# A change to a kernel

A Trainium2 kernel in Tile. Each change is traced through the code before it is run; then its result is given, and at the end why.

## The inputs

From the reference program:

~~~python
D_MODEL = 1024
BATCH = 1
SEQ = 128
DEPTH = 2
DEC_BATCH = 1
DEC_SEQ = 512
PAST_LEN = 256
GRID_W = 64
MIX_W = D_MODEL // 2
N_RET_HEADS = 4
RET_DK = MIX_W // N_RET_HEADS
RET_DV = MIX_W // N_RET_HEADS
RET_CHUNK = 128
SSM_CH = MIX_W
SSM_GROUP = 16
SSM_GROUPS = SSM_CH // SSM_GROUP
SSM_STATE = 64
NA_HEADS = 8
NA_HEAD_DIM = MIX_W // NA_HEADS
NA_KR = 8
NA_KW = 16
N_BRANCH = 3
D_FF = ((8 * D_MODEL // 3 + 127) // 128) * 128
ROPE_BASE = 10000.0
LN_EPS = 1e-5
NEG_INF = -1e30
DEEPNORM_ALPHA = (2 * DEPTH) ** 0.25
DEEPNORM_BETA = (8 * DEPTH) ** -0.25
IN_SPLITS = (MIX_W, MIX_W, MIX_W, MIX_W, SSM_CH, MIX_W, MIX_W, MIX_W, N_BRANCH * D_MODEL)
IN_COLS = sum(IN_SPLITS)
kernel_name = 'hybrid_diffusion_retention_s5_natten_step'
~~~

The reference program's inputs, by name, type and shape:

~~~text
x_prompt: float32 [1, 128, 1024]
x_sample: float32 [1, 512, 1024]
state_ret: float32 [1, 2, 2, 4, 128, 128]
state_ssm: float32 [1, 2, 2, 32, 64, 2]
cache_na_k: float32 [1, 2, 256, 8, 64]
cache_na_v: float32 [1, 2, 256, 8, 64]
c: float32 [1, 1024]
c_ctx: float32 [1024]
w_ada: float32 [2, 1024, 6144]
b_ada: float32 [2, 6144]
w_in: float32 [2, 1024, 7168]
ret_decay: float32 [2, 2, 4]
ssm_a_re: float32 [2, 2, 32, 64]
ssm_a_im: float32 [2, 2, 32, 64]
ssm_log_dt: float32 [2, 2, 32]
ssm_b_re: float32 [2, 32, 64, 16]
ssm_b_im: float32 [2, 32, 64, 16]
ssm_c_re: float32 [2, 2, 32, 16, 64]
ssm_c_im: float32 [2, 2, 32, 16, 64]
ssm_d: float32 [2, 512]
ssm_w_glu: float32 [2, 512, 512]
na_rpb: float32 [2, 8, 15, 31]
w_branch: float32 [2, 3, 512, 1024]
w_o: float32 [2, 1024, 1024]
ln1_g: float32 [2, 1024]
ln1_b: float32 [2, 1024]
w_up: float32 [2, 1024, 5632]
conv_w: float32 [2, 3, 5632]
conv_b: float32 [2, 5632]
w_down: float32 [2, 2816, 1024]
ln2_g: float32 [2, 1024]
ln2_b: float32 [2, 1024]
~~~

## The kernel

This version passes the check below. Parts that the changes do not touch are left out, as marked.

~~~python
import itertools
import math
from contextlib import ExitStack
import numpy as np
import concourse.bass as bass
import concourse.tile as tile
from concourse import mybir
from concourse._compat import with_exitstack
FT = mybir.dt.float32
FR = mybir.dt.float32r
I32 = mybir.dt.int32
AF = mybir.ActivationFunctionType
OP = mybir.AluOpType
AX = mybir.AxisListType
P = 128
D = 1024
DEPTH = 2
LP, LS = 128, 512
T = LP + LS
HALF = T // 2
NFF = 22
U = 642
GR = 32
NCH = T // 8
HC = NCH + 2
ALPHA = (2 * DEPTH) ** 0.25
EPS = 1e-5
NEG = -1e30
RI = ("re", "im")
# ... lines 30 to 37 stand in the diff
    def put(i, x):
        a[:, CO[i]:CO[i + 1]] = x.reshape(P, -1)
    p = np.arange(P)
    put(C_ID, np.eye(P, dtype=np.float32))
    sel = np.zeros((P, 2), np.float32)
# ... lines 43 to 45 left out
    put(C_SEL, sel)
    pos = np.arange(LS)
    freq = (np.float32(10000.0) ** (-np.arange(32, dtype=np.float32) / np.float32(32))).astype(np.float32)
    where = np.where((p // 64 == 0)[:, None], (pos // 64)[None], (pos % 64)[None]).astype(np.float32)
# ... lines 50 to 57 stand in the diff
    for ty, j in enumerate((0, 1, 3)):
        q = 16 * j + qc
        start = np.clip(q - 8, 0, 48)
        kc = min(max(16 * j - 8, 0), 32) + np.arange(32)
        ok = (kc[None] >= start[:, None]) & (kc[None] < start[:, None] + 16)
        mask[:, ty] = np.where(ok, 0.0, NEG)
    put(C_MASK, mask)
    put(C_I16, (np.arange(16)[None] == (p % 32)[:, None]).astype(np.float32))
    return a
class Kernel:
    def __init__(s, ctx, tc, A, O, dbg=None, layers=DEPTH):
        s.tc, s.nc, s.A, s.O, s.dbg, s.layers = tc, tc.nc, A, O, dbg, layers
# ... lines 70 to 75 left out
        s.ps = pool("pss", 4, space=bass.MemoryType.PSUM)
# ... lines 77 to 83 left out
    def unit(s, shape=None, dt=FT, base="u"):
        j = s.idle.pop(0)
        t = s.up.tile([P, U] if shape is None else shape, dt, name=s.name(base), tag=f"u{j}", bufs=1)
        s.place[t.name] = j
        return t
    def free(s, *tiles):
        for t in tiles:
            if isinstance(t, (list, tuple)):
                s.free(*t)
            else:
                s.idle.append(s.place.pop(t.name))
    def small(s, shape, base="s", bufs=2, dt=FT):
        return s.sp.tile(shape, dt, name=s.name(base), tag=f"{base}", bufs=bufs)
    def bank(s, shape=None, base="b"):
        j = s.idle_banks.pop(0)
        t = s.ps.tile([P, 512] if shape is None else shape, FT, name=s.name(base), tag=f"s{j}", bufs=1)
        s.banks[t.name] = j
        return t
    def drop(s, *tiles):
        for t in tiles:
            s.idle_banks.append(s.banks.pop(t.name))
# ... lines 105 to 107 left out
        if s.dbg is not None and name in s.dbg:
# ... lines 109 to 114 left out
    def project(s, ps, w, nk, x, spans, hs=(0, 1)):
        for k in range(nk):
            for part, (a, b) in enumerate(((0, 0), (0, 1), (1, 0))):
                for h in hs:
                    c0, n = spans[h]
                    s.nc.tensor.matmul(ps[h][:, :n], w[a][:, k], x[b][:, k, c0:c0 + n],
                                       start=(k == 0 and part == 0), stop=(k == nk - 1 and part == 2))
    def halves(s, slot, spans, own, behind):
        st = {}
        def first(tiles):
            st["w"] = [y.rearrange("p (k n) -> p k n", k=8) for y in tiles[0]]
            if own:
                st["ps"] = [s.bank() for _ in range(2)]
            else:
# ... lines 129 to 154 stand in the diff
        s.raw, s.done, s.nraw, s.nsplit = {}, {}, 0, 0
    def load_to(s, n):
        while s.nraw < min(n, len(s.slots), s.cap):
            ap, kind, w = s.slots[s.nraw]
# ... lines 159 to 162 left out
    def split_to(s, n):
        while s.nsplit < min(n, len(s.slots), s.cap):
# ... lines 165 to 170 left out
            else:
                hi = s.wp.tile([P, 1024], FR, name=s.name("hi"), tag="hi", bufs=NHL)
                lo = s.wp.tile([P, 1024], FR, name=s.name("lo"), tag="lo", bufs=NHL)
# ... lines 174 to 176 left out
    def run(s, units):
        s.plan(units)
        active, at, held = [], 0, 0
# ... lines 180 to 208 left out
        nc, A = s.nc, s.A
        c = lambda i: s.cst[:, CO[i]:CO[i + 1]]
        s.cst = s.cp.tile([P, CO[C_COS]], FT, name="cst", tag="cst")
        s.ident, s.sel, s.pcol, s.i16 = c(C_ID), c(C_SEL), c(C_PCOL), c(C_I16)
# ... lines 213 to 242 left out
    def ada_rows(s, l, m, i, last):
        def emit(tiles):
# ... lines 245 to 248 left out
            acc = s.small([P, 2, 2], "aacc", 3) if last else out
# ... lines 250 to 278 left out
    def ada_unit(s, n):
        nc, chunk = s.nc, s.chunk.pop(n)
        ps = s.bank()
# ... lines 282 to 286 left out
        st = s.unit([P, 512], base="ada")
# ... lines 288 to 297 left out
    def htiles(s, w):
        hi = s.cp.tile([P, 8, 644], FR, name=s.name("hth"), tag="hth")[:, :, :w]
        lo = s.cp.tile([P, 8, 644], FR, name=s.name("htl"), tag="htl")[:, :, :w]
        return hi, lo
    def scales(s, l, which, norm):
# ... lines 303 to 305 left out
        g, be = norm
# ... lines 307 to 310 left out
    def first_h(s, n):
# ... lines 312 to 316 left out
        for k in (2 * n, 2 * n + 1):
            x = s.first_x.pop(k)
            for j, (c0, c1) in enumerate(((0, LP), (LP, T))):
                y, a, b = x[:, c0:c1], fa[:, k % 2, j:j + 1], s.adac[0][:, k, j:j + 1]
                if k % 2:
                    nc.gpsimd.tensor_scalar(y, y, a, b, op0=OP.mult, op1=OP.add)
                else:
                    nc.scalar.activation(y, y, AF.Identity, scale=a, bias=b)
            hi, lo = s.hT[0][:, k], s.hT[1][:, k]
            nc.vector.tensor_copy(hi, x)
            nc.vector.tensor_tensor(lo, x, hi.bitcast(FT), op=OP.subtract)
            s.free(x)
    def hold(s, slots):
        def emit(tiles):
# ... lines 331 to 337 stand in the diff
            st = s.small([P, 2, 6], "bst", 4)
# ... lines 339 to 345 stand in the diff
            for x in s.x[t]:
# ... lines 347 to 353 stand in the diff
                    s.nc.scalar.activation(y, y, AF.Copy, scale=r)
                    s.nc.gpsimd.tensor_tensor(y, y, s.rows[1][i], op=OP.add)
                else:
                    V.scalar_tensor_tensor(y, y, r, s.rows[1][i], op0=OP.mult, op1=OP.add)
                o = s.O["y_prompt"][0] if t == 0 else s.O["y_sample"][0, 128 * (t - 1):128 * t]
                s.nc.sync.dma_start(o[:, 512 * i:512 * i + 512], y)
    def affine_rows(s, t, g, b, out):
# ... lines 361 to 380 stand in the diff
    def vec_rows(s, name, l):
        out = []
        for i in range(2):
            t = s.unit([P, 512], base=name)
            s.nc.sync.dma_start(t, bass.AP(tensor=s.A[name].tensor,
                                             offset=s.A[name].offset + l * D + 512 * i, ap=[[0, P], [1, 512]]))
            out.append(t)
        return out
    def vec_cols(s, name, l):
        t = s.small([P, 8], name + "c", 1)
# ... lines 391 to 425 left out
    def ret_prep(s, l):
        nc, V, G = s.nc, s.nc.vector, s.nc.gpsimd
# ... lines 428 to 430 left out
        lg = s.small([P, 8], "lg")
        u, z, z2 = (s.small([P, 8], f"lgt{i}", 1) for i in range(3))
        V.tensor_scalar(u, x, -1.0, None, op0=OP.mult)
        V.tensor_tensor(u, u, x, op=OP.min)
        nc.scalar.activation(u, u, AF.Exp)
        V.tensor_scalar(z, u, 2.0, None, op0=OP.add)
        V.reciprocal(z, z)
        V.tensor_tensor(z, z, u, op=OP.mult)
        V.tensor_tensor(z2, z, z, op=OP.mult)
# ... lines 440 to 443 left out
        V.tensor_tensor(u, u, z, op=OP.mult)
        V.tensor_scalar(x, x, 0.0, None, op0=OP.min)
        V.scalar_tensor_tensor(lg, u, -2.0, x, op0=OP.mult, op1=OP.add)
        nlg = s.small([P, 8], "nlg")
        V.tensor_scalar(nlg, lg, -1.0, None, op0=OP.mult)
        lnsc = s.small([P, 1], "lnsc")
        V.memset(lnsc, -0.5 * math.log(128.0))
        dec = s.small([P, 8], "pdec")
        for d in range(2):
# ... lines 453 to 564 stand in the diff
            V.bn_stats(st[:, t], ob[:, t])
        for t in range(5):
            V.bn_aggr(mv[:, t], st[:, t])
        s.rsqrt(rs, mv[:, :, 1], 5)
        for t in range(5):
            V.tensor_scalar(ob[:, t], ob[:, t], mv[:, t, 0:1], rs[:, t:t + 1], op0=OP.subtract, op1=OP.mult)
        yield
        p1, p2 = s.bank([P, 4, 128]), s.bank([P, 128])
        nc.tensor.transpose(p2, ob[:, 0], s.ident)
        for t in range(4):
            nc.tensor.transpose(p1[:, t], ob[:, t + 1], s.ident)
        r = s.unit([P, T], base="ro")
        nc.scalar.activation(r[:, :LP], p2, AF.Copy)
        nc.scalar.activation(r[:, LP:], p1.rearrange("p t n -> p (t n)"), AF.Copy)
# ... lines 579 to 589 stand in the diff
            t = s.unit([P, T], base="rgt")
            nc.scalar.activation(s.both(t), s.two(ps), AF.Tanh, scale=0.5)
            V.scalar_tensor_tensor(s.both(t), s.both(t), 1.0, s.two(ps), op0=OP.add, op1=OP.mult)
            r = s.rout[h]
            V.tensor_tensor(r, r, t, op=OP.mult)
            hi, lo = s.unit([P, T], FR, "rohi"), s.unit([P, T], FR, "rolo")
            nc.scalar.activation(hi, r, AF.Copy, scale=0.5)
            V.scalar_tensor_tensor(lo, r, 0.5, hi.bitcast(FT), op0=OP.mult, op1=OP.subtract)
            s.free(r, t)
            s.rout[h] = (hi, lo)
        return s.a_unit(s.A["w_in_a"][l, 44 + h], evac, **kw)
    def attention(s, l):
        nc, V, G = s.nc, s.nc.vector, s.nc.gpsimd
        for kt4 in range(4):
# ... lines 604 to 652 left out
            pt = s.bank([P, 128])
# ... lines 654 to 673 left out
            pt = s.bank([P, 2, 128])
# ... lines 675 to 681 left out
            po = s.bank([P, 128])
            for e in range(2):
                c0 = 128 * i + 64 * e
# ... lines 685 to 755 left out
        hi, lo = s.unit([P, T], FR, base + "hi"), s.unit([P, T], FR, base + "lo")
# ... lines 757 to 759 left out
        V = s.nc.vector
# ... lines 761 to 766 left out
        V.tensor_tensor(q, q, t, op=OP.mult)
        for _ in range(7):
            V.scalar_tensor_tensor(q, q, 2.0, q, op0=OP.add, op1=OP.mult)
    def cmul(s, E, o, x, y, tmp):
        E.tensor_tensor(o[0], x[0], y[0], op=OP.mult)
        E.tensor_tensor(tmp, x[1], y[1], op=OP.mult)
        E.tensor_tensor(o[0], o[0], tmp, op=OP.subtract)
        E.tensor_tensor(o[1], x[0], y[1], op=OP.mult)
        E.tensor_tensor(tmp, x[1], y[0], op=OP.mult)
        E.tensor_tensor(o[1], o[1], tmp, op=OP.add)
    @staticmethod
    def beside(a, b):
        for n, _ in enumerate(a):
# ... lines 780 to 795 left out
    def ssm_powers(s, l):
        nc, V, G, A = s.nc, s.nc.vector, s.nc.gpsimd, s.A
# ... lines 798 to 807 left out
        ab, e, inv, neg = sm("ab"), sm("e"), sm("inv"), sm("neg")
        V.tensor_scalar(lre, lre, -1e-4, None, op0=OP.min)
        V.scalar_tensor_tensor(ab, ldt, -1.0, ldt, op0=OP.mult, op1=OP.max)
        V.tensor_scalar(ab, ab, 80.0, None, op0=OP.min)
        s.expm1(e, ab, sh)
        V.tensor_scalar(e, e, 1.0, None, op0=OP.add)
        V.reciprocal(inv, e)
        V.tensor_scalar(neg, ldt, 0.0, None, op0=OP.is_lt)
        V.tensor_tensor(inv, inv, neg, op=OP.mult)
        V.tensor_scalar(neg, neg, -1.0, 1.0, op0=OP.mult, op1=OP.add)
        V.tensor_tensor(e, e, neg, op=OP.mult)
        V.tensor_tensor(e, e, inv, op=OP.add)
# ... lines 820 to 822 left out
        V.tensor_tensor(x, lre, e, op=OP.mult)
        V.tensor_scalar(x, x, -80.0, None, op0=OP.max)
        s.expm1(q, x, sh)
        V.tensor_tensor(th, lim, e, op=OP.mult)
        V.tensor_scalar(n, th, 1.0 / (2 * math.pi), None, op0=OP.mult)
        big = 1.5 * 2.0 ** 23
        V.tensor_scalar(n, n, big, None, op0=OP.add)
        V.tensor_scalar(n, n, -big, None, op0=OP.add)
        hi = 6.28125
# ... lines 832 to 836 left out
        nc.scalar.activation(s2, th, AF.Sin, scale=0.5)
# ... lines 838 to 840 left out
        V.tensor_tensor(cm, s2, s2, op=OP.mult)
# ... lines 842 to 858 left out
        V.tensor_tensor(d2, lre, lre, op=OP.mult)
        V.tensor_tensor(t2, lim, lim, op=OP.mult)
        V.tensor_tensor(d2, d2, t2, op=OP.add)
# ... lines 862 to 877 left out
        pt = [s.unit([P, 8, GR], base="pf") for _ in range(2)]
        tm = s.unit([P, 8, GR], base="pft")
# ... lines 880 to 884 left out
        for i in range(2):
# ... lines 886 to 888 left out
            st = s.unit([P, 2, 128], base="pdt")
# ... lines 890 to 902 left out
        dc = s.small([P, 8], "sp_dc", 1)
# ... lines 904 to 908 left out
        td = s.dp.tile([GR, 32, 240], FT, name=s.name("td"), tag=f"td{l}")
        md = s.dp.tile([P, GR, P], FT, name=s.name("md"), tag=f"md{l}")
        s.ssm[l].update(ed=ed, gd=gd, md=md, td=td, f=f, px=px2, dc=dc, pd=pd)
# ... lines 912 to 918 stand in the diff
            pm = [s.unit([P, 4, 2, 64], base="epm") for _ in range(2)]
            be2 = s.unit([P, 2, 4, 64], base="ebe")
            be = [be2[:, i] for i in range(2)]
            for i in range(2):
                nc.sync.dma_start(pm[i].rearrange("p g d n -> p (g d n)"),
                                    bass.AP(tensor=pd[i].tensor, offset=pd[i].offset + g0 * P,
                                            ap=[[0, 16], [GR * P, 8], [1, 4 * P]]))
                x = A["b_entry_" + RI[i]]
                nc.sync.dma_start(be[i].rearrange("p g n -> p (g n)"),
                                    bass.AP(tensor=x.tensor, offset=x.offset + l * 16 * GR * 64 + g0 * 64,
# ... lines 929 to 935 stand in the diff
            yield
    def ssm_exit(s, l):
        nc, V, G, A = s.nc, s.nc.vector, s.nc.gpsimd, s.A
# ... lines 939 to 943 left out
        ct = [s.unit([P, GR, 16], base="ct") for i in range(2)]
        tm = s.unit([P, GR, 16], base="bst")
# ... lines 946 to 954 left out
        for b in range(8):
            g0 = 4 * b
            o = [s.unit([P, 4, 10, 16], base="go") for _ in range(2)]
            tm = s.unit([P, 4, 10, 16], base="gtm")
            pv = [x.rearrange("p k g -> p g k")[:, g0:g0 + 4, :, None].to_broadcast([P, 4, 10, 16]) for x in px]
            cv = [x[:, g0:g0 + 4, None, :].to_broadcast([P, 4, 10, 16]) for x in ct]
# ... lines 961 to 988 left out
        mv = md.rearrange("(c m) g n -> m c g n", m=8)
# ... lines 990 to 992 left out
    def ssm_states(s, l):
        nc, V, G, A = s.nc, s.nc.vector, s.nc.gpsimd, s.A
# ... lines 995 to 1006 left out
        for b in range(8):
# ... lines 1008 to 1015 left out
            for i in range(2):
                E = V.tensor_copy
                hv = H[:, i].rearrange("p n g -> p g n")[:, 4 * b:4 * b + 4]
                if i:
                    E = lambda o, x: nc.scalar.activation(o, x, AF.Copy)
# ... lines 1021 to 1029 left out
        for t in range(64):
            nq = 2 if t < 16 else 1
            c0, cs = (t, slice(t, t + 18, 17)) if nq == 2 else (17 + t, slice(17 + t, 18 + t))
# ... lines 1033 to 1056 left out
        nc, V = s.nc, s.nc.vector
# ... lines 1058 to 1089 left out
        for ct in range(4):
# ... lines 1091 to 1098 left out
    def glu_unit(s, l, i):
        def emit(tiles):
            nc = s.nc
            w = [y.rearrange("p (k n) -> p k n", k=4) for y in tiles[0]]
            for c in range(2):
                ct = 2 * i + c
# ... lines 1105 to 1116 left out
                hi, lo = s.unit([P, T], FR, "sohi"), s.unit([P, T], FR, "solo")
# ... lines 1118 to 1130 left out
    def branch_unit(s, l, b, i, **kw):
        def emit(tiles):
# ... lines 1133 to 1138 left out
            for c in range(2):
                ct = 2 * i + c
# ... lines 1141 to 1161 left out
    def res_unit(s, slots, nk, lhs, l, which, q, alpha, rows=range(5), last=(), behind=None, then=None):
        def emit(tiles):
# ... lines 1164 to 1166 left out
            for t in rows:
# ... lines 1168 to 1188 left out
                if bk is not None:
                    s.drop(bk)
                if behind and t in behind:
                    then(behind[t])
            if last:
# ... lines 1194 to 1210 stand in the diff
        s.nc.vector.tensor_tensor(acc[1], acc[0], acc[1], op=OP.mult)
        hi, lo = s.unit(dt=FR, base="hdh"), s.unit(dt=FR, base="hdl")
        s.split(hi, lo, acc[1])
        s.free(acc)
        s.hid[i] = (hi, lo)
    def up_unit(s, l, i):
        def emit(tiles):
            acc = []
            for ab in range(2):
                w = [y.rearrange("p (k n) -> p k n", k=8) for y in tiles[ab]]
                ps = s.pa.tile([P, 2, 512], FT, name=s.name("pa"), tag="a", bufs=2)
                ps = [ps[:, h] for h in range(2)]
                s.project(ps, w, 8, s.hT, s.UP_SPANS)
                acc.append(s.conv3(ps, i, ab))
            s.up_end(i, acc)
        return dict(slots=[(s.A["w_up"][l, i], "w", 1024), (s.A["w_up"][l, 22 + i], "w", 1024)], emit=emit, cost=2)
# ... lines 1227 to 1235 stand in the diff
        def emit(tiles):
            w = [y.rearrange("p (k n) -> p k n", k=8) for y in tiles[0]]
            ps = s.pa.tile([P, 2, 512], FT, name=s.name("pa"), tag="a", bufs=2)
            ps = [ps[:, h] for h in range(2)]
            s.project(ps, w, 8, s.hT, s.UP_SPANS)
            done(1, 1)(ps)
        last = dict(slots=[(s.A["w_up"][l, 23], "w", 1024)], emit=emit, cost=1)
        return [x[0] for x in parts], [x[1] for x in parts] + [last]
    def down_unit(s, l, gi, q, rows=range(5), last=(), **kw):
# ... lines 1245 to 1249 left out
        def lhs(k, t):
            c0 = 0 if t == 0 else 2 + 128 * t
# ... lines 1252 to 1254 left out
    def action(f, **kw):
        return dict(slots=[], emit=lambda tiles: f(), **kw)
    def layer(s, l):
        nc, A, O = s.nc, s.A, s.O
        units = []
        add = units.append
# ... lines 1261 to 1263 left out
            def f(ps):
                t = store[h] = s.unit([P, T], base="qk")
                nc.scalar.activation(s.both(t), s.two(ps), AF.Copy)
            return f
        def keep_q(store, h):
            def f(ps):
                t = s.unit([P, T], base="nq")
                nc.scalar.activation(t[:, :LP], ps[:, 0, :LP], AF.Copy, scale=0.125)
                v = t[:, LP:].rearrange("p (j r c) -> p r j c", j=4, c=16)
                for e, (r0, n, c0) in enumerate(((0, 3, LP), (3, 5, 0))):
                    for r in range(n):
                        nc.scalar.activation(v[:, r0 + r], ps[:, e, c0 + 64 * r:c0 + 64 * r + 64]
                                             .rearrange("p (j c) -> p j c", c=16), AF.Copy, scale=0.125)
                store[h] = t
            return f
        def keep_rows(store, hf):
            def f(t, ps):
                if t % 2 == 0:
                    store.setdefault(hf, []).append(s.unit([P, 2, 256], base="rw"))
                o = store[hf][t // 2][:, t % 2]
                nc.scalar.activation(o, ps, AF.Copy)
            return f
        def keep_nv(hf):
            def f(t, ps):
                if t == 0:
                    if hf == 0:
                        s.nvp = s.unit([P, 2, 256], base="nv")
                    x = s.nvp[:, hf]
                else:
                    x = s.unit([P, 256], base="nvt")
                nc.scalar.activation(x, ps, AF.Copy)
                if t == 0:
                    nc.sync.dma_start(O["new_cache_na_v"][0, l].rearrange("t h d -> t (h d)")
                                        [:, 256 * hf:256 * hf + 256], x)
                    s.nvd[hf] = s.dp.tile([LS, 256], FT, name=s.name("nvd"), tag=f"nvd{l}{hf}")
                else:
# ... lines 1300 to 1317 stand in the diff
        rets = [gen(s.retention(l, h), RATE_R) for h in range(4)]
        if l == 0:
            add(s.action(lambda: s.ret_prep(0)))
        slots = s.win(l, 2)
        if l == 0:
            for ct in range(4):
                add(s.a_unit(slots[ct] if ct > 1 else None, keep_u(ct, HALF)))
        else:
            parts = [s.halves(slots[ct], s.FIRST_SPANS, ct == 2, keep_u(ct, 384)) for ct in range(3)]
            units += [x[0] for x in parts] + [s.late] + [x[1] for x in parts]
            add(s.a_unit(slots[3], keep_u(3, HALF)))
        if l:
            add(s.action(lambda: None, start=[ssm]))
# ... lines 1331 to 1367 left out
        for i in range(4):
            add(s.branch_unit(l, 2, i, need=[na]))
            if i in (0, 3):
                add(s.action(lambda i=i: load_x(i // 3)))
        last = l == s.layers - 1
        def before1():
            s.cols = [s.vec_cols(n, l) for n in ("ln1_g", "ln1_b")]
            s.conv = s.small([P, 4, 44], "conv", 1)
            nc.sync.dma_start(s.conv[:, :3], A["conv_w"][l])
            nc.sync.dma_start(s.conv[:, 3], A["conv_b"][l])
            s.ab = s.scales(l, 1, s.cols)
        def norm1(ts):
            if ts[0] == 0:
                s.hT = s.htiles(644)
                for y in s.hT:
                    z = y.bitcast(FT)
# ... lines 1384 to 1391 stand in the diff
                s.cols = [s.vec_cols(n, l) for n in ("ln2_g", "ln2_b")]
                s.ab = s.scales(l + 1, 0, s.cols)
        def norm2(ts):
            if last:
                s.last_norm(ts)
                return
            if ts[0] == 0:
# ... lines 1399 to 1406 stand in the diff
                    nc.sync.dma_start(s.xd[:, t, 512 * i:512 * i + 512], s.x[t][i])
            if ts[-1] == 4:
                s.free(s.rows)
        add(s.action(before1))
        for q, rows, rest in TURNS:
            add(s.res_unit([(A["w_o"][l, q, i], "w", 1024) for i in range(2)], 8,
                           lambda k, t: [y[:, 128 * t:128 * t + 128] for y in s.mT[k]], l, 0, q, True, rows, behind=rest, then=norm1))
        def end1():
            s.free(list(s.mT), s.gate.pop((l, 0, 0)), s.gate.pop((l, 0, 1)))
            s.rows = [s.vec_rows(n, l) for n in ("ln1_g", "ln1_b")]
        add(s.action(end1))
# ... lines 1418 to 1427 left out
        add(s.action(lambda: norm1((3, 4))))
        units += second
        add(s.action(affine1, start=[s.preps[l + 1]] if l + 1 < s.layers else ()))
        for gi, (k0, nk) in enumerate(GROUPS):
# ... lines 1432 to 1434 left out
            if gi == 0:
                add(s.action(lambda: [s.make_gate(l, 1, i) for i in range(2)]))
            if gi + 1 < len(GROUPS):
                units += [s.down_unit(l, gi, q, last=range(k0, k0 + nk) if q == 3 else ()) for q in range(4)]
# ... lines 1439 to 1451 stand in the diff
    @staticmethod
    def spread(units, extra, first, last):
        n, m = last - first, len(extra)
        out = units[:first]
        done = 0
        for i in range(n):
            out.append(units[first + i])
            while done < m and done * n < (i + 1) * m:
                out.append(extra[done])
                done += 1
        return out + extra[done:] + units[last:]
    def build(s):
        s.adac, s.bcol, s.gate, s.ret, s.ssm = {}, {}, {}, {}, {}
# ... lines 1465 to 1478 left out
        def rest():
# ... lines 1480 to 1482 left out
        def rows(l, a, b, first):
            r = lambda i, last: [s.ada_rows(l, m, i, last) for m in range(a // 2, b // 2)]
            return r(first, False) + [s.action(lambda: s.cond_rows(1 - first))] + r(1 - first, True)
# ... lines 1486 to 1488 left out
        for l in range(s.layers):
            u = [s.action(lambda l=l: s.begin(l))] + s.layer(l)
            find = lambda: [i for i, x in enumerate(u) if x["emit"].__qualname__.endswith("res_unit.<locals>.emit")]
            at = find()
            if l + 1 < s.layers:
                extra = [s.action(lambda l=l: s.ada_begin(l + 1))] + rows(l + 1, 0, 16, 0)
                u = s.spread(u, extra, at[w] + 1, at[-w])
            u = s.spread(u, ([s.action(lambda: s.cond_rows(1))] if ADA[2] else []) + rows(l, 40, 48, 1), at[w - 1] + ADA[0], at[w - 1] + ADA[3])
            u = s.spread(u, [s.action(lambda: s.cond_rows(0))] + rows(l, 16, 40, 0) + ([done] if ADA[2] else []), ADA[1], at[0] - 3 - ADA[2])
            u.insert(find()[-w], done)
            units += u
        s.run(units)
# ... lines 1501 to 1512 stand in the diff
    Kernel(ctx, tc, A, O, dbg, layers).build()
_OUTS = [("y_prompt", (1, 128, 1024)), ("y_sample", (1, 512, 1024)), ("new_state_ret", (1, 2, 2, 4, 128, 128)),
         ("new_state_ssm", (1, 2, 2, 32, 64, 2)), ("new_cache_na_k", (1, 2, 128, 8, 64)),
         ("new_cache_na_v", (1, 2, 128, 8, 64))]
def arrange(i):
    L = DEPTH
    i = {k: np.asarray(v) for k, v in i.items()}
    a = {"consts": constants()}
    def cols(x):
        return np.moveaxis(x.reshape(x.shape[:-1] + (-1, P)), -1, -2)
# ... lines 1523 to 1568 left out
def program(arrays, dbg_shapes=None, layers=DEPTH):
    import concourse.bacc as bacc
    nc = bacc.Bacc("TRN2", target_bir_lowering=False, num_devices=1)
    A = {k: nc.dram_tensor("in_" + k, v.shape, mybir.dt.from_np(v.dtype), kind="ExternalInput").ap()
         for k, v in arrays.items()}
    O = {k: nc.dram_tensor("out_" + k, sh, FT, kind="ExternalOutput").ap() for k, sh in _OUTS}
# ... lines 1575 to 1584 left out
~~~

## The check

Each version is built for the chip and then run in the instruction-level simulator with its race detector on. The run must end, and the outputs must be finite and agree with the reference within bounds. A version can fail by a data race, a semaphore race, a deadlock, NaN or inf, wrong values, a read of memory that it has not written, or a refusal by the build. The simulator fills memory that was never written with NaN and refuses most reads of bytes that still belong to an earlier tile. Tile gives a tile its slot at its first write; tiles of one tag take their slots in the order in which the code first writes them, while other ready work may be reordered; a deadlock over slots is found when the kernel is built. The race detector takes semaphore waits and drains, with what follows from them, as order. Queue order serves between TensorE's matmuls and transposes, except in the row-tile case below; on another engine it does not order a compute instruction's write after an earlier compute instruction's read, whatever the distance. It also counts as data races, when nothing orders them, two engines on one PSUM bank and 32-partition quadrant, reads included; two matmuls from different row tiles of one tiling mode into one bank and quadrant; and two Pool instructions in which different Q7 cores both read or both write the same 16 partitions, the cores being counted from each operand's start partition. A wait on an engine's compute instruction covers its earlier compute instructions. Most reads of SBUF or PSUM bytes last written under another tensor's name are refused, padding included.

## Change 1, to the kernel above

~~~diff
--- before.py
+++ after.py
@@ -30,8 +30,9 @@
 GROUPS = ((0, 6), (6, 6), (12, 4), (16, 6))
 TURNS = ((0, range(5), {}), (1, range(3), {}), (2, range(3), {}), (3, range(5), {2: (0, 1, 2)}), (2, (3, 4), {}),
          (1, (3, 4), {}))
+LAST_TURNS = TURNS[:-1] + ((1, (3, 4), {3: (3,)}),)
 C_ID, C_SEL, C_PCOL, C_MASK, C_I16, C_COS, C_SIN, C_DST, C_IROW = range(9)
-CW = (128, 2, 2, 96, 16, 512, 512, 896, 512)
+CW = (128, 2, 2, 96, 16, 512, 512, 128, 128)
 CO = [sum(CW[:i]) for i in range(len(CW) + 1)]
 def constants():
     a = np.zeros((P, CO[-1]), np.float32)
@@ -50,8 +51,8 @@
     ang = (where * freq[p % 32][:, None]).astype(np.float32)
     put(C_COS, np.cos(ang.astype(np.float64)).astype(np.float32))
     put(C_SIN, np.sin(ang.astype(np.float64)).astype(np.float32) * np.where(p % 64 < 32, -1, 1)[:, None])
-    put(C_DST, (np.arange(896)[None] - 384 - p[:, None]).astype(np.float32))
-    put(C_IROW, np.broadcast_to(np.arange(1, LS + 1, dtype=np.float32), (P, LS)))
+    put(C_DST, (p[None] - p[:, None]).astype(np.float32))
+    put(C_IROW, np.broadcast_to(np.arange(1, P + 1, dtype=np.float32), (P, P)))
     put(C_PCOL, np.stack([127.0 - p, p], 1).astype(np.float32))
     qc = p % 16
     mask = np.zeros((P, 3, 32), np.float32)
@@ -129,26 +130,30 @@
                 pa = s.pa.tile([P, 2, 512], FT, name=s.name("pa"), tag="a", bufs=2)
                 st["ps"] = [pa[:, h] for h in range(2)]
             s.project(st["ps"], st["w"], 8, s.hT, spans, (0,))
+            behind(st["ps"], (0,))
         def second(tiles):
             s.project(st["ps"], st["w"], 8, s.hT, spans, (1,))
-            behind(st["ps"])
+            behind(st["ps"], (1,))
             if own:
                 s.drop(*st["ps"])
         return (dict(slots=[(slot, "w", 1024)], emit=first, cost=0.6, hold=1), dict(slots=[], emit=second, cost=0.4, hold=-1))
     def split(s, hi, lo, src, eng=None):
         s.nc.scalar.activation(hi, src, AF.Copy)
         (eng or s.nc.vector).tensor_tensor(lo, src, hi.bitcast(FT), op=OP.subtract)
-    def rsqrt(s, y, v, n):
-        V = s.nc.vector
+    def rsqrt(s, y, v, n, V=None):
+        V = V or s.nc.vector
         t = s.small([P, 5], "rst", 2)[:, :n]
         w = s.small([P, 5], "rsw", 2)[:, :n]
         V.tensor_scalar(w, v, EPS, None, op0=OP.add)
-        V.tensor_scalar(t.bitcast(I32), w.bitcast(I32), 1, None, op0=OP.arith_shift_right)
-        V.tensor_scalar(y.bitcast(I32), t.bitcast(I32), -1.0, float(0x5F3759DF), op0=OP.mult, op1=OP.add)
-        for _ in range(3):
-            V.tensor_tensor(t, y, y, op=OP.mult)
-            V.scalar_tensor_tensor(t, t, -0.5, w, op0=OP.mult, op1=OP.mult)
-            V.scalar_tensor_tensor(y, t, 1.5, y, op0=OP.add, op1=OP.mult)
+        V.tensor_scalar(y.bitcast(I32), w.bitcast(I32), -0.5, float(0x5F3759DF), op0=OP.mult, op1=OP.add)
+        c = 0.375 ** 0.5
+        V.tensor_tensor(t, y, y, op=OP.mult)
+        V.scalar_tensor_tensor(t, t, -c, w, op0=OP.mult, op1=OP.mult)
+        V.scalar_tensor_tensor(t, t, 10 / 3 * c, t, op0=OP.add, op1=OP.mult)
+        V.scalar_tensor_tensor(y, t, 1.875, y, op0=OP.add, op1=OP.mult)
+        V.tensor_tensor(t, y, y, op=OP.mult)
+        V.scalar_tensor_tensor(t, t, -0.5, w, op0=OP.mult, op1=OP.mult)
+        V.scalar_tensor_tensor(y, t, 1.5, y, op0=OP.add, op1=OP.mult)
     def plan(s, units):
         s.units, s.cap = units, FIRST
         s.slots = [x for u in units for x in u["slots"]]
@@ -331,7 +336,7 @@
             s.held += tiles
         s.held = []
         return dict(slots=[(x, "w", 1024) for x in slots], emit=emit)
-    def norm_stats(s, ts):
+    def norm_stats(s, ts, last=False):
         nc, n = s.nc, len(ts)
         mv, r = s.small([P, 3, 2], "mv", 2), s.small([P, 3], "rs", 2)
         for j, t in enumerate(ts):
@@ -339,7 +344,7 @@
             for i in range(2):
                 nc.vector.bn_stats(st[:, i], s.x[t][i])
             nc.vector.bn_aggr(mv[:, j], st)
-        s.rsqrt(r[:, :n], mv[:, :n, 1], n)
+        s.rsqrt(r[:, :n], mv[:, :n, 1], n, s.nc.gpsimd if (ts[0], last) in CHAIN else None)
         return [(mv[:, j, 0:1], r[:, j:j + 1]) for j in range(n)]
     def norm_rows(s, ts):
         for t, (m, r) in zip(ts, s.norm_stats(ts)):
@@ -347,7 +352,7 @@
                 s.nc.vector.tensor_scalar(x, x, m, r, op0=OP.subtract, op1=OP.mult)
     def last_norm(s, ts):
         V = s.nc.vector
-        for t, (m, r) in zip(ts, s.norm_stats(ts)):
+        for t, (m, r) in zip(ts, s.norm_stats(ts, True)):
             for i, y in enumerate(s.x[t]):
                 V.scalar_tensor_tensor(y, y, m, s.rows[0][i], op0=OP.subtract, op1=OP.mult)
                 if t in TAIL:
@@ -361,20 +366,21 @@
         for i, x in enumerate(s.x[t]):
             s.nc.gpsimd.tensor_tensor(x, x, g[i], op=OP.mult)
             s.nc.gpsimd.tensor_tensor(out[i], x, b[i], op=OP.add)
-    def rows_to_h(s, t, a, b, c0):
+    def rows_to_h(s, ts, a, b, c0):
         nc = s.nc
-        j = 0 if t == 0 else 1
-        for q in range(2):
-            pt = s.bank([P, 4, 128])
-            for i in range(4):
-                k = 4 * q + i
-                nc.tensor.transpose(pt[:, i], s.x[t][q][:, 128 * i:128 * i + 128], s.ident)
-            h = s.unit([P, 4, 128], base="hm")
-            for i in range(4):
-                k = 4 * q + i
-                nc.scalar.activation(h[:, i], pt[:, i], AF.Identity, scale=a[:, k, j:j + 1], bias=b[:, k, j:j + 1])
+        j, n = 0 if ts[0] == 0 else 1, len(ts)
+        for q in range(0, 8, 4 // n):
+            pt = s.bank([P, 4 // n, n, 128])
+            h = s.unit([P, 4 // n, 128 * n], base="hm")
+            for i in range(4 // n):
+                for m, t in enumerate(ts):
+                    c = 128 * ((q + i) % 4)
+                    nc.tensor.transpose(pt[:, i, m], s.x[t][(q + i) // 4][:, c:c + 128], s.ident)
+            for i in range(4 // n):
+                nc.scalar.activation(h[:, i], pt[:, i].rearrange("p m n -> p (m n)"), AF.Identity,
+                                     scale=a[:, q + i, j:j + 1], bias=b[:, q + i, j:j + 1])
             s.drop(pt)
-            hi, lo = (y[:, 4 * q:4 * q + 4, c0:c0 + 128] for y in s.hT)
+            hi, lo = (y[:, q:q + 4 // n, c0:c0 + 128 * n] for y in s.hT)
             nc.vector.tensor_copy(hi, h)
             nc.vector.tensor_tensor(lo, h, hi.bitcast(FT), op=OP.subtract)
             s.free(h)
@@ -453,112 +459,102 @@
             V.tensor_tensor(dec[:, 4 * d:4 * d + 4], lg[:, 4 * d:4 * d + 4],
                             s.pcol[:, d:d + 1].to_broadcast([P, 4]), op=OP.mult)
         nc.scalar.activation(dec, dec, AF.Exp, bias=lnsc)
-        s.ret[l] = (lg, nlg, lnsc, dec)
+        whole = s.small([P, 8], "wdec")
+        nc.scalar.activation(whole, lg, AF.Exp, scale=128.0)
+        s.ret[l] = (lg, nlg, lnsc, dec, whole)
     def ret_consts(s):
         c = s.A["consts"]
-        s.cos, s.sin, s.irow = (s.unit([P, LS], base="rc") for _ in range(3))
-        for x, i in ((s.cos, C_COS), (s.sin, C_SIN), (s.irow, C_IROW)):
+        s.cos, s.sin, s.near = s.unit([P, LS], base="rc"), s.unit([P, LS], base="rc"), s.unit([P, 2, 128], base="rc")
+        for x, i in ((s.cos, C_COS), (s.sin, C_SIN)):
             s.nc.sync.dma_start(x, c[:, CO[i]:CO[i + 1]])
-        s.dst = {c0: s.unit([P, T], base="rc") for c0 in (0, 256)}
-        for c0, x in s.dst.items():
-            s.nc.sync.dma_start(x, c[:, CO[C_DST] + c0:CO[C_DST] + c0 + T])
+        s.nc.sync.dma_start(s.near.rearrange("p a n -> p (a n)"), c[:, CO[C_DST]:CO[C_DST] + 256])
     def retention(s, l, h):
         nc, V, G = s.nc, s.nc.vector, s.nc.gpsimd
         hf, i = h // 2, h % 2
         if h == 0:
             s.ret_consts()
-        lg, nlg, lnsc, dec = s.ret[l]
+        lg, nlg, lnsc, dec, whole = s.ret[l]
         ksc = 128.0 ** -0.5
         q, k, v = s.rq[h], s.rk[h], s.rv[hf]
-        s0 = s.unit([P, 2, 128], base="s0")
+        col = lambda x, d: x[:, 4 * d + h:4 * d + h + 1]
+        S = [s.unit([P, 4, 128], base="sr") for _ in range(2)]
         for d in range(2):
-            nc.sync.dma_start(s0[:, d], s.A["state_ret"][0, l, d, h])
-        lf, lb = lg[:, h:h + 1], lg[:, 4 + h:5 + h]
-        strips = []
-        for c0 in (0, 256):
-            a, b = s.unit([P, T], base="str"), s.unit([P, T], base="stb")
-            V.tensor_scalar(a, s.dst[c0], 0.0, lf, op0=OP.max, op1=OP.mult)
-            V.tensor_scalar(b, s.dst[c0], 0.0, nlg[:, 4 + h:5 + h], op0=OP.min, op1=OP.mult)
-            G.tensor_tensor(a, a, b, op=OP.add)
-            nc.scalar.activation(a, a, AF.Exp, bias=lnsc)
-            V.scalar_tensor_tensor(a[:, 384 - c0:512 - c0], s.ident, ksc, a[:, 384 - c0:512 - c0],
-                                   op0=OP.mult, op1=OP.add)
-            strips.append(a)
-            s.free(b)
-        rp = []
-        for x in (q, k):
+            nc.sync.dma_start(S[d][:, 3 * d], s.A["state_ret"][0, l, d, h])
+        m = s.unit([P, 4, 128], base="rmk")
+        V.tensor_scalar(m[:, 0], s.near[:, 0], 0.0, col(lg, 0), op0=OP.max, op1=OP.mult)
+        V.tensor_scalar(m[:, 1], s.near[:, 0], 0.0, col(nlg, 1), op0=OP.min, op1=OP.mult)
+        V.tensor_tensor(m[:, 0], m[:, 0], m[:, 1], op=OP.add)
+        nc.scalar.activation(m[:, 0], m[:, 0], AF.Exp, bias=lnsc)
+        V.scalar_tensor_tensor(m[:, 0], s.ident, ksc, m[:, 0], op0=OP.mult, op1=OP.add)
+        for d in range(2):
+            nc.scalar.activation(m[:, 2 + d], s.near[:, 1, ::-1] if d else s.near[:, 1], AF.Exp, scale=col(lg, d))
+        for x in (k, q):
             t1 = s.unit([P, LS], base="rt")
             for b in range(4):
                 nc.scalar.activation(t1[32 * b:32 * b + 32], x[32 * (b ^ 1):32 * (b ^ 1) + 32, LP:T], AF.Copy)
-            rp.append(t1)
-        pk = s.bank([P, 128])
-        nc.tensor.transpose(pk, k[:, :LP], s.ident)
-        kd = s.unit([P, 2, 128], base="kd")
-        for d in range(2):
-            V.tensor_scalar(kd[:, d], pk, dec[:, 4 * d + h:4 * d + h + 1], None, op0=OP.mult)
-        s.drop(pk)
-        for x, t1 in zip((q, k), rp):
             V.tensor_tensor(t1, t1, s.sin, op=OP.mult)
             G.tensor_tensor(x[:, LP:T], x[:, LP:T], s.cos, op=OP.mult)
             V.tensor_tensor(x[:, LP:T], x[:, LP:T], t1, op=OP.add)
             s.free(t1)
         yield
-        pst = s.bank([P, 2, 128])
-        vp = v[0][:, 0, 128 * i:128 * i + 128]
+        kd = [s.unit([P, 4, 128], base="kd") for _ in range(2)]
+        pk = s.bank([P, 128])
+        nc.tensor.transpose(pk, k[:, :LP], s.ident)
         for d in range(2):
-            nc.tensor.matmul(pst[:, d], kd[:, d], vp, start=True, stop=True)
-        so = s.unit([P, 2, 128], base="so")
-        nc.scalar.activation(so, pst, AF.Copy)
-        s.drop(pst)
+            V.tensor_scalar(kd[d][:, 3], pk, col(dec, d), None, op0=OP.mult)
+        s.drop(pk)
+        pk = s.bank([P, 4, 128])
+        for t in range(4):
+            nc.tensor.transpose(pk[:, t], k[:, LP + 128 * t:LP + 128 * t + 128], s.ident)
         for d in range(2):
-            nc.sync.dma_start(s.O["new_state_ret"][0, l, d, h], so[:, d])
-        s.free(kd, so)
+            nc.scalar.activation(kd[d][:, :3], pk[:, d:d + 3], AF.Copy, scale=col(dec, d))
+        s.drop(pk)
+        qd = [s.unit([P, 4, 128], base="qd") for _ in range(2)]
+        for d in range(2):
+            G.tensor_tensor(qd[d], q[:, LP:T].rearrange("p (t n) -> p t n", t=4),
+                            m[:, 2 + d:3 + d].to_broadcast([P, 4, 128]), op=OP.mult)
+        pt = s.bank([P, 4, 128])
+        for t in range(4):
+            c = slice(LP + 128 * t, LP + 128 * t + 128)
+            nc.tensor.matmul(pt[:, t], k[:, c], q[:, c], start=True, stop=True)
+        at = s.unit([P, 5, 128], base="att")
+        V.tensor_tensor(at[:, 1:], pt, m[:, :1].to_broadcast([P, 4, 128]), op=OP.mult)
+        s.drop(pt)
         yield
         pt = s.bank([P, 128])
         nc.tensor.matmul(pt, k[:, :LP], q[:, :LP], start=True, stop=True)
+        V.tensor_tensor(at[:, 0], pt, m[:, 0], op=OP.mult)
+        s.drop(pt)
+        s.free(q, k)
+        rows = lambda t: v[t // 2][:, t % 2, 128 * i:128 * i + 128]
+        so = s.unit([P, 2, 128], base="so")
+        for d in range(2):
+            pst = s.bank([P, 4, 128])
+            for t in range(4):
+                nc.tensor.matmul(pst[:, t], kd[d][:, t], rows(t + 1 + d if t < 3 else 0), start=True, stop=True)
+            for t in ((2, 1, 0) if d else range(3)):
+                V.scalar_tensor_tensor(S[d][:, t + 1 - d], S[d][:, t + d], col(whole, d), pst[:, t],
+                                       op0=OP.mult, op1=OP.add)
+            nc.scalar.activation(so[:, d], pst[:, 3], AF.Copy)
+            s.drop(pst)
+            nc.sync.dma_start(s.O["new_state_ret"][0, l, d, h], so[:, d])
+            yield
+        s.free(kd, so, m)
         ob = s.unit([P, 5, 128], base="ob")
-        atp = s.unit([P, 128], base="attp")
-        V.tensor_tensor(atp, pt, strips[0][:, 384:512], op=OP.mult)
-        s.drop(pt)
-        po = s.bank([P, 4, 128])
-        def score(jt):
-            pt = s.bank()
-            nc.tensor.matmul(pt, k[:, LP + 128 * jt:LP + 128 * jt + 128], q[:, LP:T], start=True, stop=True)
-            at = s.unit([P, LS], base="att")
-            st = strips[1] if jt < 2 else strips[0]
-            o = 384 - 128 * jt - (256 if jt < 2 else 0)
-            V.tensor_tensor(at, pt, st[:, o:o + LS], op=OP.mult)
-            s.drop(pt)
-            return at
-        qd = []
-        for d in range(2):
-            x = s.unit([P, LS], base="qd")
-            nc.scalar.activation(x, s.irow if d == 0 else s.irow[:, ::-1], AF.Exp, scale=lb if d else lf)
-            G.tensor_tensor(x, q[:, LP:T], x, op=OP.mult)
-            qd.append(x)
-        at = score(0)
         pp = s.bank([P, 128])
-        nc.tensor.matmul(pp, atp, vp, start=True, stop=True)
+        nc.tensor.matmul(pp, at[:, 0], rows(0), start=True, stop=True)
         nc.scalar.activation(ob[:, 0], pp, AF.Copy)
         s.drop(pp)
-        for d in range(2):
-            for t in range(4):
-                nc.tensor.matmul(po[:, t], qd[d][:, 128 * t:128 * t + 128], s0[:, d],
-                                 start=(d == 0 and t == 0), stop=False, skip_group_check=True)
-        s.free(atp, qd)
-        for jt in range(4):
-            nx = score(jt + 1) if jt < 3 else None
-            vj = v[(jt + 1) // 2][:, (jt + 1) % 2, 128 * i:128 * i + 128]
-            for t in range(4):
-                nc.tensor.matmul(po[:, t], at[:, 128 * t:128 * t + 128], vj, start=False, stop=(jt == 3),
-                                 skip_group_check=True)
-            s.free(at)
-            at = nx
-            if jt < 3:
+        po = s.bank([P, 4, 128])
+        for t in range(4):
+            nc.tensor.matmul(po[:, t], at[:, t + 1], rows(t + 1), start=True, stop=False)
+            for d in range(2):
+                nc.tensor.matmul(po[:, t], qd[d][:, t], S[d][:, t], start=False, stop=d == 1)
+            if t == 1:
                 yield
         nc.scalar.activation(ob[:, 1:], po, AF.Copy)
         s.drop(po)
-        s.free(strips, q, k)
+        s.free(at, qd, S)
         yield
         st, mv, rs = s.small([P, 5, 6], "rbst"), s.small([P, 5, 2], "rmv"), s.small([P, 5], "rrs")
         for t in range(5):
@@ -579,11 +575,10 @@
         s.drop(p2, p1)
         s.rout[h] = r
         s.free(ob)
-        s.free(s0)
         if i:
             s.free(v)
         if h == 3:
-            s.free(s.cos, s.sin, s.irow, *s.dst.values())
+            s.free(s.cos, s.sin, s.near)
     def rg_unit(s, l, h, **kw):
         def evac(ps):
             nc, V = s.nc, s.nc.vector
@@ -912,7 +907,7 @@
         yield
     def ssm_entry(s, l):
         nc, V, G, A = s.nc, s.nc.vector, s.nc.gpsimd, s.A
-        E = G if l else V
+        on = lambda b: G if l or b in POOL else V
         pd, ed = s.ssm[l]["pd"], s.ssm[l]["ed"]
         for b in range(8):
             g0 = 4 * b
@@ -929,7 +924,7 @@
                                             ap=[[GR * 64, 16], [0, 8], [1, 256]]))
             o = [s.unit([P, 4, 2, 64], base="eo") for _ in range(2)]
             tm = s.unit([P, 4, 2, 64], base="etm")
-            s.cmul(E, o, pm, [x[:, :, None, :].to_broadcast([P, 4, 2, 64]) for x in be], tm)
+            s.cmul(on(b), o, pm, [x[:, :, None, :].to_broadcast([P, 4, 2, 64]) for x in be], tm)
             for i in range(2):
                 nc.sync.dma_start(ed[b, i], o[i].rearrange("p g d n -> p (g d n)"))
             s.free(pm, be2, o, tm)
@@ -1194,17 +1189,19 @@
                 s.free([s.hid.pop(k) for k in last])
         return dict(slots=slots, emit=emit, cost=nk * len(rows) / 20)
     UP_SPANS = ((0, 386), (384, 260))
-    def conv3(s, ps, i, ab):
-        nc, c, x = s.nc, 22 * ab + i, s.unit(base="cv")
+    def conv3(s, ps, i, ab, x=None, hs=(0, 1)):
+        nc, c, x = s.nc, 22 * ab + i, s.unit(base="cv") if x is None else x
         cw = lambda tap: s.conv[:, tap, c:c + 1]
         spans = ((0, 384), (384, 258))
-        for h, (o, n) in enumerate(spans):
+        for h in hs:
+            o, n = spans[h]
             nc.scalar.activation(x[:, o:o + n], ps[h][:, 1:1 + n], AF.Identity, scale=cw(1), bias=cw(3))
-        for h, (o, n) in enumerate(spans):
+        for h in hs:
+            o, n = spans[h]
             for tap in (0, 2):
                 nc.vector.scalar_tensor_tensor(x[:, o:o + n], ps[h][:, tap:tap + n], cw(tap), x[:, o:o + n],
                                                op0=OP.mult, op1=OP.add)
-        if ab == 0:
+        if ab == 0 and 1 in hs:
             nc.scalar.activation(x, x, AF.Gelu_apprx_tanh)
         return x
     def up_end(s, i, acc):
@@ -1227,9 +1224,11 @@
     def up_first(s, l):
         acc = [[], []]
         def done(i, ab):
-            def f(ps):
-                acc[i].append(s.conv3(ps, i, ab))
-                if ab:
+            def f(ps, hs=(0, 1)):
+                if 0 in hs:
+                    acc[i].append(None)
+                acc[i][ab] = s.conv3(ps, i, ab, acc[i][ab], hs)
+                if ab and 1 in hs:
                     s.up_end(i, acc[i])
             return f
         parts = [s.halves(s.A["w_up"][l, 22 * ab + i], s.UP_SPANS, i == 1, done(i, ab)) for i, ab in ((0, 0), (0, 1), (1, 0))]
@@ -1300,18 +1299,23 @@
                     nc.sync.dma_start(s.nvd[hf][128 * (t - 1):128 * t], x)
                     s.free(x)
             return f
+        su = {}
         def keep_u(ct, at):
-            def f(ps):
-                if ct == 0:
+            def f(ps, hs=(0, 1)):
+                if ct == 0 and 0 in hs:
                     s.ud = s.dp.tile([512, T], FT, name=s.name("ud"), tag=f"ud{l}")
                     s.yd = s.dp.tile([GR, 16, 8, NCH], FT, name=s.name("yd"), tag=f"yd{l}")
-                t = s.unit([P, 8, NCH], base="su")
+                if 0 in hs:
+                    su[ct] = s.unit([P, 8, NCH], base="su")
+                t = su[ct]
                 v = t.rearrange("p m n -> p n m")
-                for h, (c0, c1) in enumerate(((0, at), (at, T))):
+                for h in hs:
+                    c0, c1 = ((0, at), (at, T))[h]
                     nc.scalar.activation(v[:, c0 // 8:c1 // 8], (ps[:, h] if at == HALF else ps[h])[:, :c1 - c0].rearrange("p (n m) -> p n m", m=8),
                                          AF.Copy)
-                nc.sync.dma_start(s.ud[128 * ct:128 * ct + 128], t.rearrange("p m n -> p (m n)"))
-                s.free(t)
+                if 1 in hs:
+                    nc.sync.dma_start(s.ud[128 * ct:128 * ct + 128], t.rearrange("p m n -> p (m n)"))
+                    s.free(t)
             return f
         ssm = gen(s.ssm_run(l), RATE_T) if l else s.preps[0]
         na = gen(s.attention(l), RATE_N)
@@ -1384,8 +1388,8 @@
                     for c0, n in ((0, 1), (129, 2), (643, 1)):
                         nc.vector.memset(z[:, :, c0:c0 + n], 0.0)
             s.norm_rows(ts)
-            for t in ts:
-                s.rows_to_h(t, *s.ab, 1 if t == 0 else 3 + 128 * t)
+            for p in ((0,), (1, 2)) if ts[0] == 0 else (ts,):
+                s.rows_to_h(p, *s.ab, 1 if p[0] == 0 else 3 + 128 * p[0])
         def before2():
             s.rows = [s.vec_rows(n, l) for n in ("ln2_g", "ln2_b")]
             if not last:
@@ -1399,8 +1403,8 @@
                 s.hT = s.htiles(T)
                 s.xd = s.dp.tile([P, 5, D], FT, name=s.name("xd"), tag="xd")
             s.norm_rows(ts)
-            for t in ts:
-                s.rows_to_h(t, *s.ab, 128 * t)
+            for p in ((0,), (1, 2)) if ts[0] == 0 else (ts,):
+                s.rows_to_h(p, *s.ab, 128 * p[0])
             for t in ts:
                 s.affine_rows(t, *s.rows, s.x[t])
                 for i in range(2):
@@ -1439,13 +1443,13 @@
         if not last:
             add(s.action(lambda: s.ret_prep(l + 1)))
         add(s.action(before2))
-        for q, rows, rest in TURNS:
+        for q, rows, rest in LAST_TURNS if last else TURNS:
             add(s.down_unit(l, len(GROUPS) - 1, q, rows, behind=rest, then=norm2))
         def end2():
             s.free(list(s.hid.values()), s.gate.pop((l, 1, 0)), s.gate.pop((l, 1, 1)))
             s.hid.clear()
         add(s.action(end2))
-        s.late = s.action(lambda: norm2((3, 4)))
+        s.late = s.action(lambda: norm2((4,) if last else (3, 4)))
         if last:
             add(s.late)
         return units
@@ -1501,12 +1505,14 @@
     def begin(s, l):
         for n in ("rq", "rk", "rv", "rout", "nq", "nk", "nvd", "nout", "gy", "sout", "gts", "hid"):
             getattr(s, n).clear()
-OWN, FIRST = True, 3
-TAIL = (0, 1)
+FIRST = 3
+TAIL = (0, 1, 2)
+POOL = (3,)
+CHAIN = ((0, True), (3, True), (4, True), (0, False))
 SCALE_G, SPLIT_G = 0, 2
 BETWEEN = (0, 0, 0, 8)
 ADA = (14, 36, 14, 17)
-RATE_R, RATE_N, RATE_S, RATE_T, RATE_P = 2, 3, 1.5, 1, 0.4
+RATE_R, RATE_N, RATE_S, RATE_T, RATE_P = 2.5, 3, 1.5, 0.8, 0.4
 NU, NRAW, NHL, SPLIT_AHEAD, LEAD = 37, 4, 3, 2, 2
 @with_exitstack
 def tile_hybrid_step(ctx, tc, A, O, dbg=None, layers=DEPTH):
~~~

### Trace

1. Hunks in order.
 - LAST_TURNS is new. The C_DST and C_IROW widths go from 896 and 512 to 128 and 128, with new `put` values.
 - `halves` calls `behind` per half.
 - `rsqrt` has a new seed, a third-order step and an engine argument. `norm_stats` picks Pool through CHAIN.
 - `rows_to_h` takes a pair of tokens: bank [P,4//n,n,128], unit `hm`.
 - `ret_prep` adds small `wdec`. `ret_consts` loads `near`. `retention` becomes chunked, with units S, m, kd, qd, at, so, ob and banks pk, pt, pst, pp, po.
 - `ssm_entry` moves block 3 of layer 0 to Pool. `conv3`, `up_first` and `keep_u` work by half. `norm1` and `norm2` pair tokens. The last turn normalises row 3 early.
 - TAIL, POOL, CHAIN and the rates change, and OWN goes.

2. Constants. The offsets before C_DST sum to 128+2+2+96+16+512+512 = 1268, unchanged. C_DST is 1268..1396 and C_IROW 1396..1524. `near` loads columns 1268..1524: near[:,0] = n-p and near[:,1] = 1..128. All 256 columns are written by one DMA under `near`. `s.cst` ends at C_COS and is untouched. The printed lines have no remaining use of `s.dst` or `s.irow`.

3. `rsqrt` values. The seed is -0.5*bits + 0x5F3759DF in fp32; near 1e9 the spacing is 64, harmless in a seed. With h = w*y*y, t = -c*h, then (t + 10/3*c)*t = c²h² - (10/3)c²h. Since c² = 0.375 this is 0.375h² - 1.25h, and adding 1.875 gives the third-order step. An error of 3.5% falls to about 1e-4, and one Newton step brings it to about 1e-8. Every read of t and w follows a write of that `[:, :n]`.

4. Is `rsqrt` legal on Pool? Operands `mv`, `r`, `rst` and `rsw` are SBUF small tiles, never PSUM. All start at partition 0, so core k always handles the same 16 partitions and no cross-core access arises. The Trainium skill's "GPSIMD Engine Reference" gives each core its native partitions for ordinary compute. Tile waits order the Vector `bn_aggr` before it and the Vector use of `r` after. Whether the builder takes `scalar_tensor_tensor` on Pool is not stated in the skill; this stays as a small risk.

5. `rows_to_h`. For n=1, q is 0, 4, with four transposes each, as before. For ts=(1,2), n=2 and q is 0, 2, 4, 6. At q=6, i=1: k=7, source x[t][1], c=384. The bank holds 2*2*128 = 512 fp32, exactly one. h is [P,2,256]. The destination is hi[:,6:8,131:387]; token 2 was at 259, so the two are contiguous. For (3,4), 387..643 leaves pad column 643 alone. The pads 0, 129, 130 and 643 stay zeroed. In norm2 the base is 128*p[0], also contiguous. The scale column j is 0 only for token 0, which is never paired.

6. Retention mask. m[:,0] = exp(max(n-p,0)*lf - min(n-p,0)*lb + lnsc) + ident*ksc, the old strip's diagonal block. m[:,1] is scratch. m[:,2] = exp(lf*(n+1)) and m[:,3] = exp(lb*(128-n)). All have writers before `qd` and `at` read them. Old code used `scale=lb if d else lf`, which agrees with col(lg,d).

7. State recurrence by hand. Forward: S[0][:,0] is the DMA'd state; t=0 writes S[0][:,1] from S[0][:,0]*whole + pst[:,0], where pst[:,0] uses kd[0][:,0] (chunk 0, decay 127-p) and rows(1). t=2 writes slot 3. Distance is (n+1)+(127-p), correct for the preceding chunk, and `whole` is exp(128*lg). Backward: the DMA fills slot 3; t=2 writes slot 2 from slot 3 and pst[:,2], with kd[1][:,2] = pk[:,3] and rows(4); t=0 writes slot 0 with chunk 1 and rows(2). Distance is (128-n)+p, correct. All four slots of both tiles are written before the po matmuls.

8. Prompt state: kd[d][:,3] from the prompt transpose, rows(0), pst[:,3]. It is copied to so[:,d] and sent by DMA. `rows(4)` is v[2][:,0], inside the list of three units. The ksc factor enters once, in `dec` or in the mask.

9. Does `start=True` on several slices of one bank lose sums? In pst and pt each group is a single matmul. In po, slice t runs start, d=0, d=1, then slice t+1 starts. The skill's "PSUM — Partial Sum Buffer" says first_mm clears bits and not data, so the finished slice keeps its sum. No po groups interleave in code order. A reordering because S is late is covered by Tile's same-bank order between TensorE instructions.

10. PSUM readers. Vector reads pst[:,0..2] and Scalar reads pst[:,3] of one bank. Tile orders any same-bank pair from two engines, so these reads are serialised. `V.scalar_tensor_tensor(S.., pst)` has one PSUM input. Pool's `qd` reads only q and m in SBUF. Scalar `AF.Copy` with a column scale has the same form as `scale=r` in `last_norm`.

11. Banks. Within retention each bank is dropped before the next, and only po crosses a yield. The old body held po plus pt, pp at once. No growth.

12. Units. Constants fall from 5 to 3. Per head the old peak is s0, 2 strips, ob, atp, 2 qd, 2 at = 9, plus q and k. The new is S 2, m, kd 2, qd 2, at = 8 plus q and k, then 9 with `so` after q and k go. That is lower. Largest shape is 640 elements against U=642. The three early `su` and `cv` units live longer; before `up_first` the mT tiles (16) are freed in `end1`. The full total at layer 1's start cannot be formed.

13. Frees. q, k go after the prompt score matmul and `qd`; later matmuls use qd, kd and S. m goes after its last reader, at[:,0]. kd and so go after both d. at, qd and S go after po. Every reuse of a tag follows those accesses in code, so no slot cycle arises.

14. Halves. `keep_u` h=0 reads ps[0][:, :384] into v[:,0:48] and h=1 fills 48:80 before the DMA. `conv3` h=0 reads ps[0] up to column 385 of 386; h=1 starts at 384 with 258 columns. The unit comes back through `acc[i][ab]`. The lists append in order (0,0), (0,1), (1,0), then the default call appends acc[1][1]. Gelu runs only with half 1, over the complete x.

15. Last turn. When q=1 reaches t=3, turns 0, 3, 2 and now 1 have covered row 3, so norm2((3,)) has all quarters; late handles (4,). s.rows was loaded in before2. The CHAIN keys (3,True) and (4,True) match. The body of `res_unit` is left out; the existing call at t=2 has the same form. Block 3 on Pool uses only tensor_tensor on SBUF.

16. No printed line gives a fault. The riskiest new access is the po accumulation with S[d][:,t], closed by the recurrence filling slots 0..3 and by one group closing before the next start. What remains is the Pool `scalar_tensor_tensor`, the unseen use of OWN and unit pressure, all of which would show at the build. The forecast is a pass.

Verdict before the run: it passes the check (chance of passing: 77 in 100).

### Result

The version was refused by the build.

~~~text
ValueError: I-8557: Engine Pool is invalid for TensorScalarPtr instruction. Must be DVE. A scalar_tensor_tensor runs only on the Vector engine (DVE), and the compiler refuses the program. Use nc.vector.scalar_tensor_tensor
  line 1390, in norm1: s.norm_rows(ts)
  line 350, in norm_rows: for t, (m, r) in zip(ts, s.norm_stats(ts)):
  line 347, in norm_stats: s.rsqrt(r[:, :n], mv[:, :n, 1], n, s.nc.gpsimd if (ts[0], last) in CHAIN else None)
  line 151, in rsqrt: V.scalar_tensor_tensor(t, t, -c, w, op0=OP.mult, op1=OP.mult)
~~~

## Trying a fix

Step 4 found this fault as its open risk: change 1 lets `norm_stats` hand `s.nc.gpsimd` to `rsqrt`, and line 151, reached from `norm1` through CHAIN key (0, False), is a `scalar_tensor_tensor`, which the message allows only on DVE. Three more such lines follow it.

~~~diff
--- before.py
+++ after.py
@@ -142,17 +142,24 @@
         (eng or s.nc.vector).tensor_tensor(lo, src, hi.bitcast(FT), op=OP.subtract)
     def rsqrt(s, y, v, n, V=None):
-        V = V or s.nc.vector
+        dve = V is None
+        V = s.nc.vector if dve else V
         t = s.small([P, 5], "rst", 2)[:, :n]
         w = s.small([P, 5], "rsw", 2)[:, :n]
+        def step(o, f, z, op0):
+            if dve:
+                V.scalar_tensor_tensor(o, t, f, z, op0=op0, op1=OP.mult)
+            else:
+                V.tensor_scalar(t, t, f, None, op0=op0)
+                V.tensor_tensor(o, t, z, op=OP.mult)
         V.tensor_scalar(w, v, EPS, None, op0=OP.add)
         V.tensor_scalar(y.bitcast(I32), w.bitcast(I32), -0.5, float(0x5F3759DF), op0=OP.mult, op1=OP.add)
         c = 0.375 ** 0.5
         V.tensor_tensor(t, y, y, op=OP.mult)
-        V.scalar_tensor_tensor(t, t, -c, w, op0=OP.mult, op1=OP.mult)
-        V.scalar_tensor_tensor(t, t, 10 / 3 * c, t, op0=OP.add, op1=OP.mult)
-        V.scalar_tensor_tensor(y, t, 1.875, y, op0=OP.add, op1=OP.mult)
+        step(t, -c, w, OP.mult)
+        step(t, (10 if dve else 5) / 3 * c, t, OP.add)
+        step(y, 1.875 if dve else 5 / 6, y, OP.add)
         V.tensor_tensor(t, y, y, op=OP.mult)
-        V.scalar_tensor_tensor(t, t, -0.5, w, op0=OP.mult, op1=OP.mult)
-        V.scalar_tensor_tensor(y, t, 1.5, y, op0=OP.add, op1=OP.mult)
+        step(t, -0.5, w, OP.mult)
+        step(y, 1.5, y, OP.add)
     def plan(s, units):
         s.units, s.cap = units, FIRST
~~~

On Pool every fused step becomes `tensor_scalar` and `tensor_tensor`, so line 151's refusal cannot recur. Where input and output are both t, the pair gives (t + 5c/3)², that is 0.375h² - 1.25h + 25/24; adding 5/6 restores 1.875. No tile is added and the Vector path keeps its instructions. The build stopped in a `norm1`, so unit pressure at layer 1 and Pool's int32 seed remain untested. They are the main risks, and a pass stays likelier. Chance of passing: 77 in 100.

The patched version passed the check.

The run confirms that Pool accepts the seed, with its int32 views, and the unfused steps, and that the forecast's unit pressure does not bite; it was not run on a chip. "Three more such lines follow it" is false: four follow line 151, five in all. The patch cures the fault and gives up no part of the change; its price is ten Pool instructions in place of those five. No other printed place needs mending.

## Why change 1 failed

The deciding rule comes from the build's message: this instruction must be on the Vector engine, wherever its operands lie. Values, order and space play no part. Before the change the same kind of line stood in `rsqrt`, protected by the fixed `V = s.nc.vector`. The remaining `CHAIN` keys, `(0, True)`, `(3, True)` and `(4, True)`, would have sent `last_norm` into it too (not run).

On a chip. The build refuses this version, so no program exists and nothing reaches a chip.

The trace in hindsight. Step 4 went wrong. It asked about the right instruction, `scalar_tensor_tensor` on Pool, and left it as a small risk; step 16 then forecast a pass with that question open, and its "No printed line gives a fault" is false of the five lines in `rsqrt`. Legality was settled for memory, partitions and cores, but not for the instruction. The printed code gave a warning: every other printed `scalar_tensor_tensor` is on Vector, while printed Pool calls are `tensor_tensor` and one `tensor_scalar` in `first_h`. The patched version keeps Pool in `rsqrt` by using just those two kinds there.

Step 12 miscounts the old peak. `s.free(atp, qd)` precedes the second `score`, so s0, two strips, ob, atp, two qd and one at make 8, not 9. The new count of 8 beside q and k equals it; only the constants, 5 to 3, make the total lower. Step 11 says the old body held po, pt and pp together; `score` drops its bank before `pp` is taken, so it held two at most. Its sentence that each bank is dropped before the next is also too broad: `p1` and `p2` at the end of `retention` are held together, in both versions. None of these slips bears on the result.

To carry over. When a change passes a different engine into a helper, list each instruction the helper issues and check that this engine accepts that instruction: `scalar_tensor_tensor` is refused on Pool even with all operands in SBUF.
